# A change to a kernel

A Trainium2 kernel in Tile for eight cores. Each change is traced through the code before it is run; then its result is given, and at the end why.

## The inputs

From the reference program:

~~~python
D_MODEL = 1024
BATCH = 1
SEQ = 1024
DEPTH = 1
CHUNK = 64
A_HEADS = 8
A_EXPAND = 128
A_FDIM = A_HEADS * A_EXPAND
A_IDIM = D_MODEL
A_HEAD_I = A_IDIM // A_HEADS
B_EXPAND = 2
B_INNER = B_EXPAND * D_MODEL
B_HEADDIM = 64
B_HEADS = B_INNER // B_HEADDIM
B_GROUPS = 4
B_HG = B_HEADS // B_GROUPS
B_STATE = 128
B_CONV = 4
B_CONV_DIM = B_INNER + 2 * B_GROUPS * B_STATE
D_FF = -(-8 * D_MODEL // (3 * 256)) * 256
ALPHA = (2.0 * DEPTH) ** 0.25
BETA = (8.0 * DEPTH) ** -0.25
LN_EPS = 1e-5
RMS_EPS = 1e-6
IN_SPLITS = (A_FDIM, A_FDIM, A_IDIM, A_IDIM, B_INNER, B_CONV_DIM, B_HEADS, D_MODEL, D_MODEL)
IN_DIM = sum(IN_SPLITS)
kernel_name = "hybrid_hgrn2_mamba2_deepnorm_adaln"
F32 = jnp.float32
_first_inputs = setup_float32
_narrow_inputs = setup_float32
~~~

The reference program's inputs, by name, type and shape, before any split over the cores:

~~~text
x: bfloat16 [1, 1024, 1024]
c: bfloat16 [1, 1024]
w_ada: bfloat16 [1, 1024, 6144]
b_ada: bfloat16 [1, 6144]
w_in: bfloat16 [1, 1024, 11296]
hgrn_lb: bfloat16 [2, 1024]
hgrn_gnorm: bfloat16 [1, 128]
ssm_conv_w: bfloat16 [1, 4, 3072]
ssm_conv_b: bfloat16 [1, 3072]
ssm_dt_bias: bfloat16 [1, 32]
ssm_a_log: bfloat16 [1, 32]
ssm_d: bfloat16 [1, 32]
ssm_norm: bfloat16 [1, 2048]
w_branch_a: bfloat16 [1, 1024, 1024]
w_branch_b: bfloat16 [1, 2048, 1024]
w_o: bfloat16 [1, 1024, 1024]
ln1_g: bfloat16 [1, 1024]
ln1_b: bfloat16 [1, 1024]
w_ffn_gate: bfloat16 [1, 1024, 2816]
w_ffn_up: bfloat16 [1, 1024, 2816]
w_ffn_down: bfloat16 [1, 2816, 1024]
ln2_g: bfloat16 [1, 1024]
ln2_b: bfloat16 [1, 1024]
~~~

## The kernel

This version passes the check below.

~~~python
import concourse.bass as bass
from concourse import mybir
from concourse.libnrt import ArmIdentity
from concourse.replica_groups import get_dma_mask_from_physical
from concourse.kernels.custom_comms.operand import DstId, remote_transfer
BF = mybir.dt.bfloat16
F32 = mybir.dt.float32
AF = mybir.ActivationFunctionType
OP = mybir.AluOpType
ENG = mybir.EngineType
ALL = [list(range(8))]
by_logical = {a.logical: a.pa for a in (ArmIdentity(k, n=128) for k in range(128))}
ALPHA = 2.0 ** 0.25
KB = 1024
def input_shard_spec():
    return {}
def bc(ap, axis, n):
    a = ap.unsqueeze(axis)
    s = list(a.shape)
    s[axis] = n
    return a.to_broadcast(s)
def kernel(tc, ins, outs):
    with tc.psum_pool(name="ps", bufs=2) as ps, tc.sbuf_pool(name="P", bufs=1) as P, \
            tc.sbuf_pool(name="R", bufs=1) as R, tc.manual_schedule(engines={ENG.Activation, ENG.Pool}):
        body(tc, ins, outs, ps, P, R)
def body(tc, ins, outs, ps, P, R):
    nc = tc.nc
    pid = nc.partition_id()
    V, S, G, T = nc.vector, nc.scalar, nc.gpsimd, nc.tensor
    w_in = ins["w_in"][0].rearrange("(k p) c -> p k c", p=128)
    w_ada = ins["w_ada"][0].rearrange("(k p) c -> p k c", p=128)
    x_in = ins["x"][0]
    grp = pid // 2
    def pj(shape, dt=F32):
        return ps.tile(shape, dt, name="pj", tag="pj", bufs=3)
    def hg(shape, dt=F32):
        return ps.tile(shape, dt, name="hg", tag="hg", bufs=2)
    def ma(shape, dt=F32):
        return ps.tile(shape, dt, name="ma", tag="ma", bufs=3)
    class Region:
        def __init__(self, start):
            self.at = start
        def __call__(self, shape, dt, name, bufs=1):
            n = 4 if dt == F32 else 2
            for d in shape[1:]:
                n *= d
            n = (n + 31) // 32 * 32
            t = [R.tile(shape, dt, name=f"{name}{b}", offset=self.at + b * n) for b in range(bufs)]
            self.at += n * bufs
            return t[0] if bufs == 1 else t
    stream = []
    def load(out, in_, depth=4):
        d = nc.sync.dma_start(out=out, in_=in_)
        if len(stream) >= depth:
            tc.add_manual_dep(d.ins, stream[-depth].ins.name,
                              mybir.DependencyInfo(mybir.DependencyClass.Sync, mybir.DependencyReason.DATA),
                              reason="bounded prefetch")
        stream.append(d)
        return d
    A0, B0, C0 = 0, 60 * KB, 101 * KB + 512
    ra, rb_, rc = Region(A0 + 2 * KB), Region(B0), Region(C0)
    def order(later, earlier):
        tc.add_manual_dep(later.ins, earlier.ins.name,
                          mybir.DependencyInfo(mybir.DependencyClass.NoSync, mybir.DependencyReason.SCHED_ONLY),
                          reason="engine order")
    seq = []
    def D(inst):
        if seq:
            order(inst, seq[-1])
        seq.append(inst)
        return inst
    KALL = 41 * KB + 512
    re_ = Region(C0)
    rt = Region(A0 + 48 * KB)
    grow_d = nc.dram_tensor("grow_d", (32, 128), BF).ap()
    S.preload_act_table_set("silu_and_others")
    cT = P.tile([128, 8], BF, name="cT")
    load(cT[:], ins["c"][0].rearrange("(k p) -> p k", p=128))
    wada = re_([128, 8, 256], BF, "wada")
    xt = [re_([128, 1024], BF, f"xt{i}") for i in range(8)]
    load(xt[0][:], x_in[0:128])
    xo = P.tile([128, 1024], BF, name="xo")
    load(xo[:], x_in[bass.ds(pid * 128, 128), :])
    wadb = R.tile([128, 8, 512], BF, name="wadb", offset=A0 + KALL)
    offa, offb = pid * 256, pid * 512 + 2048
    load(wada[:], w_ada[:, :, bass.ds(offa, 256)])
    bada = P.tile([128, 6], BF, name="bada")
    nc.sync.dma_start(out=bada[:, 0:2], in_=ins["b_ada"][0, bass.ds(offa, 256)].rearrange("(s p) -> p s", p=128))
    nc.sync.dma_start(out=bada[:, 2:6], in_=ins["b_ada"][0, bass.ds(offb, 512)].rearrange("(s p) -> p s", p=128))
    for i in (1, 2):
        load(xt[i][:], x_in[i * 128:(i + 1) * 128], 6)
    identf = P.tile([128, 128], F32, name="identf")
    G.memset(identf[:], 1.0)
    G.affine_select(out=identf[:], in_=identf[:], pattern=[[1, 128]], compare_op=OP.is_equal, fill=0.0, base=0, channel_multiplier=-1)
    ident = P.tile([128, 128], BF, name="ident")
    V.tensor_copy(ident[:], identf[:])
    tri = P.tile([128, 128], BF, name="tri")
    G.memset(tri[:], 1.0)
    G.affine_select(out=tri[:], in_=tri[:], pattern=[[1, 128]], compare_op=OP.is_ge, fill=0.0, base=0, channel_multiplier=-1)
    low = P.tile([128, 128], BF, name="low")
    G.memset(low[:], 1.0)
    G.affine_select(out=low[:], in_=low[:], pattern=[[-1, 128]], compare_op=OP.is_ge, fill=0.0, base=-1, channel_multiplier=1)
    zer = P.tile([128, 128], BF, name="zer")
    V.memset(zer[:], 0.0)
    ones4 = P.tile([128, 4, 128], BF, name="ones")
    V.memset(ones4[:], 1.0)
    ones = ones4[:, 0, :]
    mhalf = P.tile([128, 4], F32, name="mhalf")
    V.memset(mhalf[:], -0.5)
    rmask = R.tile([128, 1024], BF, name="rmask", offset=A0)
    V.memset(rmask[:], 1.0)
    V.memset(rmask[:].rearrange("p (c t) -> p c t", c=8)[:, :, 0:1], 0.0)
    cond = P.tile([128, 8], BF, name="cond")
    S.activation(cond[:], cT[:], AF.Silu)
    last_mm = [None]
    def modulation(w, lo, n, tag, pre=None):
        m = P.tile([128, 8, n + 2 * (pre is not None)], F32, name=f"mod{tag}")
        with tc.collective(replica_groups=ALL, shared_outs=[m[:]], sems=1) as cc:
            own = P.tile([128, m.shape[2]], F32, name=f"mown{tag}")
            if pre:
                pre(own)
            columns(w, lo, n, own)
            inc = cc.remote_dma_broadcast_einops(m[:], own[:], remote_sem=cc.sems[0], repeat="R P F -> S P R F")
            cc.wait_inc(cc.sems[0], inc, acquire=[m[:]])
        return m
    own_done = [None]
    def columns(w, lo, n, own):
        mp = ma([128, n])
        for i in range(n):
            for k in range(8):
                last_mm[0] = T.matmul(mp[:, i:i + 1], w[:, k, i * 128:i * 128 + 128], cond[:, k:k + 1], start=(k == 0), stop=(k == 7))
        own_done[0] = V.tensor_tensor(own[:, 0:n], mp[:], bada[:, lo:lo + n], op=OP.add)
    def keep_warm(n, after):
        p = hg([128, 512])
        for _ in range(n):
            mm = T.matmul(p[:], zer[:], ones4[:].rearrange("p a b -> p (a b)"), start=True, stop=True)
            if after is not None:
                order(mm, after)
        return mm
    def own_stats(own):
        sto = P.tile([128, 2, 6], F32, name="sto")
        for h in range(2):
            D(V.bn_stats(sto[:, h, :], xo[:, h * 512:h * 512 + 512]))
        D(V.bn_aggr(own[:, 2:4], sto[:].rearrange("p a b -> p (a b)")))
        D(V.tensor_scalar_add(own[:, 3:4], own[:, 3:4], 1e-5))
        G.tensor_tensor(own[:, 3:4], own[:, 3:4], mhalf[:, 0:1], op=OP.pow)
    warm = keep_warm(9, None)
    moda = modulation(wada, 0, 2, "a", own_stats)
    keep_warm(6, last_mm[0])
    scp = P.tile([128, 2, 8], F32, name="scp")
    def sh1(k):
        return moda[:, k // 2, k % 2:k % 2 + 1]
    def load_x(i):
        d = load(xt[i][:], x_in[i * 128:(i + 1) * 128], 6)
        tc.add_manual_dep(d.ins, own_done[0].ins.name,
                          mybir.DependencyInfo(mybir.DependencyClass.Sync, mybir.DependencyReason.DATA),
                          reason="exchange first")
    load_x(3)
    load_x(4)
    load_x(5)
    def load_cols(reg, name, off, n):
        t = reg([128, 8, n], BF, name)
        load(t[:], w_in[:, :, bass.ds(off, n)])
        return t
    w_f = load_cols(ra, "w_f", pid * 128 + 1024, 128)
    load_x(6)
    load_x(7)
    w_q = load_cols(ra, "w_q", pid * 128, 128)
    w_id = ra([128, 8, 132], BF, "w_id")
    load(w_id[:, :, 0:128], w_in[:, :, bass.ds(pid * 128 + 2048, 128)])
    load(w_id[:, :, 128:132], w_in[:, :, bass.ds(pid * 4 + 9216, 4)])
    lbr = P.tile([128, 2], BF, name="lbr")
    nc.scalar.dma_start(out=lbr[:], in_=ins["hgrn_lb"][:, bass.ds(pid * 128, 128)].rearrange("r p -> p r"))
    dtb = P.tile([128, 4], BF, name="dtb")
    nc.scalar.dma_start(out=dtb[:], in_=ins["ssm_dt_bias"][0, bass.ds(pid * 4, 4)].partition_broadcast(128))
    alog = P.tile([128, 4], BF, name="alog")
    nc.scalar.dma_start(out=alog[:], in_=ins["ssm_a_log"][0, bass.ds(pid * 4, 4)].partition_broadcast(128))
    bc_off = (pid % 2) * 512 + grp * 128
    w_bc = load_cols(rb_, "w_bc", bc_off + 8192, 128)
    cw = P.tile([128, 3, 4], BF, name="cw")
    cb = P.tile([128, 3], BF, name="cb")
    gn = P.tile([128, 1], BF, name="gn")
    dsk = P.tile([128, 2], BF, name="dsk")
    nw = P.tile([128, 16], BF, name="nw")
    cwv, cbv = ins["ssm_conv_w"][0], ins["ssm_conv_b"][0]
    load(cw[:, 2], cwv[:, bass.ds(bc_off + 2048, 128)].rearrange("k p -> p k"), 6)
    load(cb[:, 2:3], cbv[bass.ds(bc_off + 2048, 128)].rearrange("(p o) -> p o", o=1), 6)
    w_x = load_cols(rb_, "w_x", pid * 256 + 6144, 256)
    load(wadb[:], w_ada[:, :, bass.ds(offb, 512)])
    for j in range(2):
        load(cw[:, j], cwv[:, bass.ds(pid * 256 + j * 128, 128)].rearrange("k p -> p k"), 6)
    load(cb[:, 0:2], cbv[bass.ds(pid * 256, 256)].rearrange("(j p) -> p j", p=128), 6)
    load(gn[:], ins["hgrn_gnorm"][0].rearrange("(p o) -> p o", o=1), 6)
    for j in range(2):
        for hh in range(2):
            load(dsk[hh * 64:hh * 64 + 64, j:j + 1],
                 ins["ssm_d"][0, bass.ds(pid * 4 + 2 * j + hh, 1)].partition_broadcast(64), 6)
    load(nw[:], ins["ssm_norm"][0].rearrange("(k p) -> p k", p=128), 6)
    wo_off = [B0, B0 + 4 * KB]
    w_g = load_cols(rb_, "w_g", pid * 128 + 3072, 128)
    w_z = load_cols(rb_, "w_z", pid * 256 + 4096, 256)
    w_ga = load_cols(rb_, "w_ga", pid * 256 + 9248, 256)
    def finish_stats(st, tag, eps=1e-5):
        mv = P.tile([128, 2], F32, name=f"mv{tag}")
        D(V.bn_aggr(mv[:], st[:].rearrange("p a b -> p (a b)")))
        rs = P.tile([128, 1], F32, name=f"rs{tag}")
        D(V.tensor_scalar_add(rs[:], mv[:, 1:2], eps))
        G.tensor_tensor(rs[:], rs[:], mhalf[:, 0:1], op=OP.pow)
        return mv[:, 0:1], rs
    def half_stats(srcs, tag):
        st = P.tile([128, len(srcs), 6], F32, name=f"bs{tag}")
        for h in range(len(srcs)):
            D(V.bn_stats(st[:, h, :], srcs[h]))
        return st
    uT = [rb_([128, 8, 512], BF, f"uT{h}") for h in range(2)]
    xn = [re_([128, 1024], BF, f"xn{i}") for i in range(8)]
    utp = {}
    tr = [None]
    pre = [(w_f, pj([128, 512])), (w_q, pj([128, 512]))]
    early = [(n, k) for n in range(2) for k in range(8)]
    def utrans(hf, k):
        tp = utp[hf, k] = (ma if k % 2 else hg)([128, 512], BF)
        for i in range(4):
            tr[0] = T.transpose(tp[:, i * 128:(i + 1) * 128], xn[hf * 4 + i][:, k * 128:(k + 1) * 128], ident[:])
    def uevict(hf, k, act):
        utrans(hf, k)
        tp = utp[hf, k]
        if act:
            S.activation(uT[hf][:, k, :], tp[:], AF.Identity, scale=scp[:, 0, k:k + 1], bias=sh1(k))
        else:
            D(V.tensor_scalar(uT[hf][:, k, :], tp[:], scp[:, 0, k:k + 1], sh1(k), op0=OP.mult, op1=OP.add))
    nmr = P.tile([128, 8], F32, name="nmr")
    def xnorm(i, act=False):
        if act:
            S.activation(xn[i][:], xt[i][:], AF.Identity, scale=moda[:, i, 3:4], bias=nmr[:, i:i + 1])
        else:
            D(V.tensor_scalar(xn[i][:], xt[i][:], moda[:, i, 2:3], moda[:, i, 3:4], op0=OP.subtract, op1=OP.mult))
    D(V.scalar_tensor_tensor(nmr[:], moda[:, :, 2], -1.0, moda[:, :, 3], op0=OP.mult, op1=OP.mult))
    xnorm(0)
    xnorm(1, True)
    xnorm(2)
    xnorm(3)
    D(V.tensor_scalar_add(scp[:, 0].rearrange("p (r b) -> p r b", b=2), moda[:, 4:8, 0:2], 1.0))
    G.tensor_scalar(xn[5][:], xt[5][:], moda[:, 5, 2:3], moda[:, 5, 3:4], op0=OP.subtract, op1=OP.mult)
    for k in range(8):
        uevict(0, k, k % 2)
    xnorm(4)
    xnorm(6)
    xnorm(7)
    def ahead(n):
        for _ in range(min(n, len(early))):
            n_, k_ = early.pop(0)
            w, p = pre[n_]
            order(T.matmul(p[:], w[:, k_, :], uT[0][:, k_, :], start=(k_ == 0), stop=(k_ == 7)), tr[0])
    ahead(4)
    for k in range(8):
        uevict(1, k, k % 2)
        ahead(2)
    ahead(16)
    start_done = seq[-1]
    def proj(w, lo, cons, pool=pj, after=None, first=None):
        for hf in range(2):
            if hf == 0 and first is not None:
                cons(hf, first, slice(0, 512))
                continue
            p = pool([128, 512])
            for k in range(8):
                mm = T.matmul(p[:], w[:, k, lo:lo + 128], uT[hf][:, k, :], start=(k == 0), stop=(k == 7))
                if after is not None:
                    order(mm, after)
            cons(hf, p, slice(hf * 512, hf * 512 + 512))
    lm = P.tile([128, 4], F32, name="lm")
    V.tensor_tensor(lm[:, 0:1], lbr[:, 0:1], lbr[:, 1:2], op=OP.max)
    V.tensor_scalar(lm[:, 1:3], lbr[:], lm[:, 0:1], None, op0=OP.subtract)
    th = ra([128, 1024], F32, "th")
    proj(w_f, 0, lambda hf, p, s: S.activation(th[:, s], p[:], AF.Tanh, scale=0.5), first=pre[0][1])
    qs = ra([128, 1024], BF, "qs")
    proj(w_q, 0, lambda hf, p, s: S.activation(qs[:, s], p[:], AF.Silu), first=pre[1][1])
    modb = modulation(wadb, 2, 4, "b")[:].rearrange("p r b -> p (r b)")
    sh2 = modb[:, 8:16]
    V.tensor_scalar_add(scp[:, 1], modb[:, 16:24], 1.0)
    kz = R.tile([128, 8, 8, 128], BF, name="Kall", offset=A0 + KALL)
    G.memset(kz[:].rearrange("p c i s -> p (c i s)").bitcast(F32), 0.0)
    Kall = kz
    S.preload_act_table_set("natural_log_exp_and_others")
    le = P.tile([128, 4], F32, name="le")
    S.activation(le[:, 0:2], lm[:, 1:3], AF.Exp)
    ea = P.tile([128, 4], F32, name="ea")
    S.activation(ea[:], alog[:], AF.Exp)
    V.tensor_tensor(le[:, 2:3], le[:, 0:1], le[:, 1:2], op=OP.add)
    V.reciprocal(le[:, 3:4], le[:, 2:3])
    lb = P.tile([128, 1], F32, name="lb")
    V.tensor_tensor(lb[:], le[:, 0:1], le[:, 3:4], op=OP.mult)
    oml = P.tile([128, 1], F32, name="oml")
    V.tensor_tensor(oml[:], le[:, 1:2], le[:, 3:4], op=OP.mult)
    homl = P.tile([128, 1], F32, name="homl")
    V.tensor_scalar_mul(homl[:], oml[:], 0.5)
    V.tensor_scalar(th[:], th[:], 1.0, homl[:], op0=OP.add, op1=OP.mult)
    t32 = ra([128, 1024], F32, "t32", 2)
    gl = t32[0]
    S.activation(gl[:], th[:], AF.Ln, bias=lb[:])
    kk = ra([128, 1024], BF, "kk")
    kk_done = V.tensor_scalar(kk[:], th[:], -1.0, oml[:], op0=OP.mult, op1=OP.add)
    bcum = ra([128, 1024], F32, "bcum")
    V.tensor_tensor_scan(bcum[:], rmask[:], gl[:], 0.0, op0=OP.mult, op1=OP.add)
    vv = rc([128, 8, 128], BF, "vv")
    dtr = P.tile([128, 8, 4], F32, name="dtr")
    for c0 in (0, 3, 6):
        n = min(3, 8 - c0)
        p = pj([128, 3, 132])
        for c in range(c0, c0 + n):
            for k in range(8):
                T.matmul(p[:, c - c0, :], uT[c // 4][:, k, (c % 4) * 128:(c % 4) * 128 + 128], w_id[:, k, :], start=(k == 0), stop=(k == 7))
        V.tensor_tensor(dtr[:, c0:c0 + n, :], p[:, 0:n, 128:132], bc(dtb[:], 1, n), op=OP.add)
        V.tensor_scalar_mul(vv[:, c0:c0 + n, :], p[:, 0:n, 0:128], 128.0 ** -0.5)
    dtf = dtr[:].rearrange("p c h -> p (c h)")
    ab = P.tile([128, 32], F32, name="ab")
    V.scalar_tensor_tensor(ab[:], dtf, -1.0, dtf, op0=OP.mult, op1=OP.min)
    S.activation(ab[:], ab[:], AF.Exp)
    S.activation(ab[:], ab[:], AF.Ln, bias=1.0)
    delta = P.tile([128, 8, 4], F32, name="delta")
    V.scalar_tensor_tensor(delta[:].rearrange("p c h -> p (c h)"), dtf, 0.0, ab[:], op0=OP.max, op1=OP.add)
    nea = P.tile([128, 4], F32, name="nea")
    V.tensor_scalar_mul(nea[:], ea[:], -1.0)
    ab16 = P.tile([128, 8, 4], BF, name="ab16")
    V.tensor_tensor(ab16[:], delta[:], bc(nea[:], 1, 8), op=OP.mult)
    abf = ab16[:].rearrange("p c h -> p (c h)")
    pd = ma([128, 64])
    T.matmul(pd[:, 0:32], low[:], abf, start=True, stop=True)
    T.matmul(pd[:, 32:64], ones, abf, start=True, stop=True)
    dd = P.tile([128, 64], F32, name="dd")
    decs, dl = dd[:, 0:32], dd[:, 32:64]
    dlast = [None]
    TA = rc([128, 4, 128], BF, "TA", 3)
    EE = rc([128, 8, 4, 128], BF, "EE")
    EA = rc([128, 8, 4, 128], BF, "EA")
    def decay_steps(c):
        G.tensor_tensor(TA[c % 3][:], bc(tri[:], 1, 4), bc(ab16[:, c, :], 2, 128), op=OP.mult)
    def decay(c):
        if c >= 3:
            decay_steps(c)
        tf = TA[c % 3][:].rearrange("p h t -> p (h t)")
        p = ma([128, 512])
        dlast[0] = T.matmul(p[:], low[:], tf, start=True, stop=True)
        S.activation(EE[:, c].rearrange("p h t -> p (h t)"), p[:], AF.Exp)
        if c:
            p = ma([128, 512])
            dlast[0] = T.matmul(p[:], ones, tf, start=True, stop=True)
            S.activation(EA[:, c].rearrange("p h t -> p (h t)"), p[:], AF.Exp)
    wo_off += [rb_.at, rb_.at + 4 * KB]
    xr = [rb_([128, 1028], BF, f"xr{j}") for j in range(3)]
    cwf = P.tile([128, 3, 4], F32, name="cwf")
    cbf = P.tile([128, 3], F32, name="cbf")
    dw = rb_([128, 3, 4, 128], BF, "dw")
    def conv(j, hf):
        p = pj([128, 512])
        for t in range(4):
            T.matmul(p[:], dw[:, j, t, :], xr[j][:, hf * 512 + t + 1:hf * 512 + t + 513], start=(t == 0), stop=(t == 3))
        return p
    def raw(j, w, lo):
        V.memset(xr[j][:, 0:4], 0.0)
        proj(w, lo, lambda hf, p, s: V.tensor_copy(xr[j][:, 4 + hf * 512:4 + hf * 512 + 512], p[:]))
    order(V.tensor_copy(cwf[:, 2], cw[:, 2]), kk_done)
    order(V.tensor_copy(cbf[:, 2:3], cb[:, 2:3]), kk_done)
    for t in range(4):
        V.tensor_scalar_mul(dw[:, 2, t, :], ident[:], cwf[:, 2, t:t + 1])
    raw(2, w_bc, 0)
    bco = rc([128, 1024], BF, "bco")
    for hf in range(2):
        S.activation(bco[:, hf * 512:hf * 512 + 512], conv(2, hf)[:], AF.Identity, bias=cbf[:, 2:3])
    over = Region(rc.at)
    bcall = R.tile([128, 8, 1024], BF, name="bcall", offset=rc.at)
    rc.at += 16 * KB
    b3 = bcum[:].rearrange("p (a s) -> p a s", s=16)
    b4 = bcum[:].rearrange("p (c t) -> p c t", c=8)
    refs = ra([128, 64], F32, "refs")
    V.tensor_copy(refs[:], b3[:, :, 7])
    d1 = t32[1]
    V.tensor_tensor(d1[:].rearrange("p (a s) -> p a s", s=16), b3, bc(refs[:], 2, 16), op=OP.subtract)
    t16 = ra([128, 1024], BF, "t16", 3)
    eq, ek, eb = t16
    S.activation(dd[:], pd[:], AF.Exp)
    S.activation(ek[:], d1[:], AF.Exp, scale=-1.0)
    Kd = ra([128, 8, 8, 16], BF, "Kd")
    V.tensor_tensor(Kd[:].rearrange("p c i s -> p (c i s)"), ek[:], kk[:], op=OP.mult)
    Edf = ra([128, 8, 8, 8], F32, "Edf")
    r3 = refs[:].rearrange("p (c i) -> p c i", c=8)
    for c in range(2):
        decay_steps(c)
    G.tensor_tensor(Edf[:], bc(r3, 3, 8), bc(r3, 2, 8), op=OP.subtract)
    G.tensor_scalar_min(Edf[:], Edf[:], 0.0)
    decay_steps(2)
    with tc.collective(replica_groups=ALL, shared_outs=[bcall[:]], sems=1) as cc:
        inc = cc.remote_dma_broadcast_einops(bcall[:], bco[:], remote_sem=cc.sems[0], repeat="R P F -> S P R F")
        cc.wait_inc(cc.sems[0], inc, acquire=[bcall[:]])
    Ee = ra([128, 8, 8, 8], BF, "Ee")
    S.activation(eq[:], d1[:], AF.Exp)
    def raw_half(j, lo, hf):
        p = pj([128, 512])
        for k in range(8):
            order(T.matmul(p[:], w_x[:, k, lo:lo + 128], uT[hf][:, k, :], start=(k == 0), stop=(k == 7)), dlast[0])
        V.tensor_copy(xr[j][:, 4 + hf * 512:4 + hf * 512 + 512], p[:])
    for j in range(2):
        V.memset(xr[j][:, 0:4], 0.0)
    decay(0)
    raw_half(0, 0, 0)
    S.activation(Ee[:], Edf[:], AF.Exp)
    decay(1)
    raw_half(0, 0, 1)
    dec = P.tile([128, 8], F32, name="dec")
    S.activation(dec[:], b4[:, :, 127], AF.Exp)
    Q = ra([128, 1024], BF, "Q")
    assert ra.at <= A0 + KALL, ra.at
    ra.at = A0 + KALL + 16 * KB
    V.tensor_tensor(Q[:], eq[:], qs[:], op=OP.mult)
    d2 = t32[0]
    V.tensor_tensor(d2[:].rearrange("p (c t) -> p c t", c=8), bc(b4[:, :, 127], 2, 128), b4, op=OP.subtract)
    el = t16[1]
    S.activation(el[:], d2[:], AF.Exp)
    S.activation(eb[:], bcum[:], AF.Exp)
    for i in range(8):
        V.tensor_tensor(Kall[:, :, i, 0:16 * (i + 1)].rearrange("p c (j s) -> p c j s", s=16),
                        Kd[:, :, 0:i + 1, :], bc(Ee[:, :, i, 0:i + 1], 3, 16), op=OP.mult)
    Kh = ra([128, 1024], BF, "Kh")
    V.tensor_tensor(Kh[:], el[:], kk[:], op=OP.mult)
    Qh = rc([128, 1024], BF, "Qh")
    V.tensor_tensor(Qh[:], eb[:], qs[:], op=OP.mult)
    for c in range(2, 8):
        decay(c)
        if c < 4:
            raw_half(1, 128, c - 2)
        if c == 4:
            before_scores = dlast[0]
    A = rc([128, 8, 128], BF, "A")
    for hf in range(2):
        p = hg([128, 4, 128])
        for c in range(4):
            for i in range(8):
                t0 = (hf * 4 + c) * 128 + i * 16
                mm = T.matmul(p[:, c, i * 16:i * 16 + 16], Kall[:, hf * 4 + c, i, :], Q[:, t0:t0 + 16], start=True, stop=True)
                if c == i == 0:
                    order(mm, before_scores)
        V.tensor_tensor(A[:, hf * 4:hf * 4 + 4, :], p[:], bc(tri[:], 1, 4), op=OP.mult)
    KhT = rc([128, 8, 128], BF, "KhT")
    for hf in range(2):
        p = hg([128, 4, 128], BF)
        for c in range(4):
            T.transpose(p[:, c, :], Kh[:, (hf * 4 + c) * 128:(hf * 4 + c + 1) * 128], ident[:])
        V.tensor_copy(KhT[:, hf * 4:hf * 4 + 4, :], p[:])
    St = rc([128, 128], F32, "St", 2)
    Sb = rc([128, 8, 128], BF, "Sb")
    for c in range(7):
        p = hg([128, 128])
        T.matmul(p[:], KhT[:, c, :], vv[:, c, :], start=True, stop=True)
        if c == 0:
            V.tensor_copy(St[1][:], p[:])
        else:
            V.scalar_tensor_tensor(St[(c + 1) % 2][:], St[c % 2][:], dec[:, c:c + 1], p[:], op0=OP.mult, op1=OP.add)
        V.tensor_copy(Sb[:, c + 1, :], St[(c + 1) % 2][:])
    gp = ma([32, 128])
    T.matmul(gp[:], modb, identf[:], start=True, stop=True)
    g16 = P.tile([32, 128], BF, name="g16")
    V.tensor_scalar_mul(g16[:], gp[:], 1.0 / ALPHA)
    growb = P.tile([128, 2, 1024], BF, name="growb")
    nc.sync.dma_start(out=grow_d[:, :], in_=g16[:])
    for s in range(2):
        nc.sync.dma_start(out=growb[:, s, :], in_=grow_d[s * 24:s * 24 + 8, :].flatten().partition_broadcast(128))
    order(V.tensor_copy(cwf[:, 0:2], cw[:, 0:2]), kk_done)
    order(V.tensor_copy(cbf[:, 0:2], cb[:, 0:2]), kk_done)
    for j in range(2):
        for t in range(4):
            V.tensor_scalar_mul(dw[:, j, t, :], ident[:], cwf[:, j, t:t + 1])
    S.preload_act_table_set("silu_and_others")
    xs = [rc([128, 1024], BF, f"xs{j}") for j in range(4)]
    for j in range(2):
        S.activation(xs[2 + j][:], bcall[:, bass.ds(grp * 2 + j, 1), :].rearrange("p a t -> p (a t)"), AF.Silu)
    for j in range(2):
        for hf in range(2):
            S.activation(xs[j][:, hf * 512:hf * 512 + 512], conv(j, hf)[:], AF.Silu, bias=cbf[:, j:j + 1])
    BT, CT = xs[2], xs[3]
    def rowscale(sums, mul, tag, p, n=4, after=None):
        r = P.tile([128, n], F32, name=f"rsc{tag}")
        V.tensor_scalar(r[:], sums, mul, 1e-6, op0=OP.mult, op1=OP.add)
        rb = P.tile([128, n], BF, name=f"rsb{tag}")
        G.tensor_tensor(rb[:], r[:], mhalf[:, 0:n], op=OP.pow)
        for c in range(n):
            mm = T.matmul(p[:, c, :], rb[:, c:c + 1].to_broadcast([128, 128]), ident[:], start=True, stop=True)
            if after is not None:
                order(mm, after)
        return mm if after is not None else p
    def a2a(cc, sem, dst, src):
        d, s_ = dst[:].rearrange("p s a t -> p s (a t)"), src[:].rearrange("p s a t -> p s (a t)")
        inc = cc.remote_dma_broadcast_einops(d, s_, remote_sem=sem, rearrange="R P S F -> S P R F")
        return lambda: cc.wait_inc(sem, inc, acquire=[d])
    Bt = rc([128, 8, 128], BF, "Bt")
    cbm = rc([128, 8, 128], BF, "cbm")
    for hf in range(2):
        p = ma([128, 4, 128], BF)
        p2 = ma([128, 4, 128])
        for c4 in range(4):
            sl = slice((hf * 4 + c4) * 128, (hf * 4 + c4 + 1) * 128)
            T.transpose(p[:, c4, :], BT[:, sl], ident[:])
            T.matmul(p2[:, c4, :], BT[:, sl], CT[:, sl], start=True, stop=True)
        V.tensor_copy(Bt[:, hf * 4:hf * 4 + 4, :], p[:])
        V.tensor_tensor(cbm[:, hf * 4:hf * 4 + 4, :], p2[:], bc(tri[:], 1, 4), op=OP.mult)
    xdt = over([128, 8, 4, 64], BF, "xdt")
    xst = over([128, 8, 4, 64], BF, "xst")
    for c in range(8):
        p = ma([128, 256], BF)
        for j in range(2):
            T.transpose(p[:, j * 128:(j + 1) * 128], xs[j][:, c * 128:(c + 1) * 128], ident[:])
        V.tensor_tensor(xdt[:, c], p[:].rearrange("p (h q) -> p h q", h=4), bc(delta[:, c, :], 2, 64), op=OP.mult)
        G.tensor_tensor(xst[:, c], xdt[:, c], bc(decs[:, c * 4:c * 4 + 4], 2, 64), op=OP.mult)
    sb = over([128, 8, 256], BF, "sb")
    st = rt([128, 256], F32, "st", 4)
    stt = rc([128, 256], F32, "stt", 2)
    def chain(c):
        p = ma([128, 256])
        T.matmul(p[:], Bt[:, c, :], xst[:, c].rearrange("p h q -> p (h q)"), start=True, stop=True)
        cur = st[(c + 1) % 4]
        if c == 0:
            V.tensor_copy(cur[:], p[:])
        else:
            tmp, prev = stt[c % 2], st[c % 4]
            V.tensor_tensor(tmp[:].rearrange("p (h q) -> p h q", h=4), prev[:].rearrange("p (h q) -> p h q", h=4), bc(dl[:, c * 4:c * 4 + 4], 2, 64), op=OP.mult)
            V.tensor_tensor(cur[:], tmp[:], p[:], op=OP.add)
        G.tensor_copy(sb[:, c + 1, :], cur[:])
    for c in range(4):
        chain(c)
    sg = rc([128, 1024], BF, "sg")
    proj(w_g, 0, lambda hf, p, s: S.activation(sg[:, s], p[:], AF.Silu))
    sendA = rc([128, 8, 1, 128], BF, "sendA")
    gnf = P.tile([128, 1], F32, name="gnf")
    order(V.tensor_copy(gnf[:], gn[:]), kk_done)
    sq = rt([128, 512], BF, "sq", 2)
    yg = rt([128, 512], BF, "yg", 2)
    for hf in range(2):
        p = hg([128, 4, 128])
        for c4 in range(4):
            c = hf * 4 + c4
            T.matmul(p[:, c4, :], vv[:, c, :], A[:, c, :], start=True, stop=(c == 0))
            if c:
                T.matmul(p[:, c4, :], Sb[:, c, :], Qh[:, c * 128:(c + 1) * 128], start=False, stop=True)
        pf = p[:].rearrange("p c t -> p (c t)")
        S.activation(sq[hf][:], pf, AF.Square)
        p2 = ma([128, 4])
        for c in range(4):
            T.matmul(p2[:, c:c + 1], sq[hf][:, c * 128:c * 128 + 128], ones4[:, 0, 0:1], start=True, stop=True)
        p3 = rowscale(p2[:], 1.0 / 128, f"h{hf}", ma([128, 4, 128]))
        V.scalar_tensor_tensor(yg[hf][:], pf, gnf[:], sg[:, hf * 512:hf * 512 + 512], op0=OP.mult, op1=OP.mult)
        V.tensor_tensor(sendA[:, hf * 4:hf * 4 + 4, 0, :], yg[hf][:].rearrange("p (c t) -> p c t", c=4), p3[:], op=OP.mult)
    recvA = P.tile([128, 8, 1, 128], BF, name="recvA")
    recvG = P.tile([128, 8, 2, 128], BF, name="recvG")
    recv2 = P.tile([128, 8, 2, 128], BF, name="recv2")
    with tc.collective(replica_groups=ALL, shared_outs=[t[:].rearrange("p s a t -> p s (a t)") for t in (recvA, recv2, recvG)], sems=3) as cc:
        got_a = a2a(cc, cc.sems[0], recvA, sendA)
        for c in range(4, 7):
            chain(c)
        zs = [rc([128, 1024], BF, f"zs{j}") for j in range(2)]
        for j in range(2):
            proj(w_z, j * 128, lambda hf, p, s: S.activation(zs[j][:, s], p[:], AF.Silu))
        for c in range(8):
            V.tensor_tensor(EE[:, c], EE[:, c], bc(cbm[:, c, :], 1, 4), op=OP.mult)
            if c:
                V.tensor_tensor(EA[:, c], EA[:, c], bc(CT[:, c * 128:(c + 1) * 128], 1, 4), op=OP.mult)
        yB = over([128, 8, 2, 128], BF, "yB")
        yt = rc([128, 512], BF, "yt", 2)
        dskf = P.tile([128, 2], F32, name="dskf")
        order(V.tensor_copy(dskf[:], dsk[:]), kk_done)
        for hf in range(2):
            yp = [pj([128, 512]) for _ in range(2)]
            for c4 in range(4):
                c = hf * 4 + c4
                for h in range(4):
                    o = yp[h // 2][(h % 2) * 64:(h % 2) * 64 + 64, c4 * 128:(c4 + 1) * 128]
                    ylmm = T.matmul(o, xdt[:, c, h, :], EE[:, c, h, :], start=True, stop=(c == 0))
                    if c:
                        ylmm = T.matmul(o, sb[:, c, h * 64:(h + 1) * 64], EA[:, c, h, :], start=False, stop=True)
            for j in range(2):
                V.scalar_tensor_tensor(yt[j][:], xs[j][:, hf * 512:hf * 512 + 512], dskf[:, j:j + 1], yp[j][:], op0=OP.mult, op1=OP.add)
                ylast = V.tensor_tensor(yB[:, hf * 4:hf * 4 + 4, j, :], yt[j][:].rearrange("p (c t) -> p c t", c=4),
                                zs[j][:, hf * 512:hf * 512 + 512].rearrange("p (c t) -> p c t", c=4), op=OP.mult)
        got_2 = a2a(cc, cc.sems[1], recv2, yB)
        sendG = rc([128, 8, 2, 128], BF, "sendG")
        gt = rt([128, 512], F32, "gt", 2)
        for j in range(2):
            def fin(hf, p, s):
                g = gt[hf]
                S.activation(g[:], p[:], AF.Tanh, scale=0.5)
                V.tensor_scalar(sendG[:, hf * 4:hf * 4 + 4, j, :], g[:].rearrange("p (c t) -> p c t", c=4), 0.5, 0.5, op0=OP.mult, op1=OP.add)
            proj(w_ga, j * 128, fin, hg, ylmm if j else None)
        got_g = a2a(cc, cc.sems[2], recvG, sendG)
        got_a()
        got_2()
        la, lbg, lc = Region(A0), Region(B0), Region(C0)
        wa_s = ins["w_branch_a"][0].rearrange("(k p) c -> p k c", p=128)
        wb_s = ins["w_branch_b"][0].rearrange("(k p) c -> p k c", p=128)
        wo_s = ins["w_o"][0].rearrange("(k p) c -> p k c", p=128)
        wa = [la([128, 2, 1024], BF, f"wa{k}") for k in range(4)]
        wb = [la([128, 2, 1024], BF, f"wb{k}") for k in range(8)]
        seq.clear()
        wo = [R.tile([128, 2, 1024], BF, name=f"wo{k}", offset=wo_off[k]) for k in range(4)]
        spare = [B0 + 8 * KB + 4 * KB * i for i in range(6)]
        assert wo_off[2] >= spare[5] + 4 * KB and wo_off[3] + 4 * KB <= C0, (wo_off, spare)
        for k in range(4):
            load(wa[k][:], wa_s[:, 2 * k:2 * k + 2], 3)
        for k in range(8):
            load(wb[k][:], wb_s[:, 2 * k:2 * k + 2], 3)
        for k in range(4):
            load(wo[k][:], wo_s[:, 2 * k:2 * k + 2], 3)
        rows = {}
        for n in ["ln1_g", "ln1_b", "ln2_g", "ln2_b"]:
            rows[n] = lc([128, 1024], BF, n)
            load(rows[n][:], ins[n][0].partition_broadcast(128))
        sqb = lc([128, 16, 128], BF, "sqb")
        yn = lc([128, 16, 128], BF, "yn")
        yw = lc([128, 16, 128], BF, "yw")
        mT = lc([128, 8, 128], BF, "mT")
        mab = lc([128, 4, 128], F32, "mab", 2)
        r1 = lc([128, 1024], F32, "r1")
        x1 = lc([128, 1024], F32, "x1")
        xh = lc([128, 1024], BF, "xh")
        u2 = lc([128, 8, 128], BF, "u2")
        sg2 = lc([128, 2, 128], BF, "sg2", 2)
        hT = lc([128, 2, 128], BF, "hT", 2)
        of = lc([128, 1024], BF, "of")
        axh = lc([128, 1024], BF, "axh")
        NB = 11
        TOP = lc.at
        wg_s = ins["w_ffn_gate"][0].rearrange("(k p) c -> p k c", p=128)
        wu_s = ins["w_ffn_up"][0].rearrange("(k p) c -> p k c", p=128)
        wd_s = ins["w_ffn_down"][0].rearrange("(k p) c -> p k c", p=128)
        slots = []
        slots += spare
        slots += [A0 + 48 * KB + 4 * KB * i for i in range(3)]
        while lc.at + 4 * KB <= 186 * KB:
            slots.append(lc.at)
            lc.at += 4 * KB
        slots += [A0 + 4 * KB * i for i in range(12)] + wo_off
        blocks = []
        for b in range(NB):
            t = []
            for i, (nm, sh, src) in enumerate((("wg", [128, 8, 256], wg_s[:, :, b * 256:(b + 1) * 256]),
                                               ("wu", [128, 8, 256], wu_s[:, :, b * 256:(b + 1) * 256]),
                                               ("wd", [128, 2, 1024], wd_s[:, 2 * b:2 * b + 2, :]))):
                w = R.tile(sh, BF, name=f"{nm}{b}", offset=slots[3 * b + i])
                load(w[:], src, 3)
                t.append(w)
            blocks.append(t)
        yb16 = recv2[:].rearrange("p r a t -> p (r a) t")
        nwf = P.tile([128, 16], F32, name="nwf")
        order(V.tensor_copy(nwf[:], nw[:]), kk_done)
        for j in range(16):
            S.activation(yw[:, j, :], yb16[:, j, :], AF.Identity, scale=nwf[:, j:j + 1])
        ps_sum = [ma([128, 1]), ma([128, 1]), hg([128, 1]), hg([128, 1])]
        for g in range(4):
            gs = slice(4 * g, 4 * g + 4)
            V.tensor_tensor(sqb[:, gs], yb16[:, gs], yb16[:, gs], op=OP.mult)
            for j in range(4):
                mm = T.matmul(ps_sum[g][:], sqb[:, g * 4 + j, :], ones4[:, 0, 0:1], start=(j == 0), stop=(j == 3))
                if g == j == 0:
                    first_sum = mm
        sums = mm
        sums0 = first_sum
        pas = [pj([128, 4, 128]) for _ in range(2)]
        def branch_a(i, after):
            for k in range(8):
                mm = T.matmul(pas[i // 4][:, i % 4, :], wa[k // 2][:, k % 2, i * 128:i * 128 + 128], recvA[:, k, 0, :], start=(k == 0), stop=(k == 7))
                if after is not None:
                    order(mm, after)
            if i % 4 == 3:
                S.activation(mab[i // 4][:], pas[i // 4][:], AF.Identity)
            return mm
        for i in range(7):
            mm = branch_a(i, sums if i > 4 else None)
            if i == 4:
                order(sums0, mm)
        ps_row = [ma([128, 1, 128]), ma([128, 1, 128]), hg([128, 1, 128]), hg([128, 1, 128])]
        pbs = [pj([128, 4, 128]) for _ in range(2)]
        for q in range(2):
            T.matmul(pbs[q][:].rearrange("p a b -> p (a b)"), zer[:], ones4[:].rearrange("p a b -> p (a b)"), start=True, stop=False)
        def branch(groups, m, after=None):
            mc = m * 128
            for k in (4 * g + i for g in groups for i in range(4)):
                mm = T.matmul(pbs[m // 4][:, m % 4, :], wb[k // 2][:, k % 2, mc:mc + 128], yn[:, k, :], start=False, stop=(k == 15 and m % 4 == 3))
                if after is not None:
                    order(mm, after)
            return mm
        def normed(g, after):
            row = rowscale(ps_sum[g][:], 1.0 / 512, f"b{g}", ps_row[g], 1, after)
            gs = slice(4 * g, 4 * g + 4)
            return row, V.tensor_tensor(yn[:, gs], yw[:, gs], ps_row[g][:].to_broadcast([128, 4, 128]), op=OP.mult)
        row0, _ = normed(0, mm)
        branch_a(7, row0)
        row = None
        for g in range(2):
            for m in range(8):
                mm = branch((g,), m, row if m == 4 else None)
                if m == 3:
                    row, ynlast = normed(g + 1, mm)
                    if g:
                        row, ynlast = normed(3, row)
        for k in range(4):
            order(V.tensor_tensor(wo[k][:], wo[k][:], bc(growb[:, 0, :], 1, 2), op=OP.mult), ylast if k < 2 else ynlast)
        got_g()
        for q in range(2):
            mq = mab[q][:].rearrange("p (r a) t -> p r a t", a=2)
            order(V.tensor_tensor(mq, mq, recvG[:, q * 2:q * 2 + 2, :, :], op=OP.mult), ynlast)
        for q in range(2):
            for m in range(4):
                branch((2, 3), q * 4 + m)
            pb = pbs[q]
            mb = r1[:, q * 512:q * 512 + 512].rearrange("p (m t) -> p m t", m=4)
            mul = V.tensor_tensor(mb.rearrange("p (r a) t -> p r a t", a=2), pb[:].rearrange("p (r a) t -> p r a t", a=2), recvG[:, 4 + q * 2:6 + q * 2, :, :], op=OP.mult)
            if q:
                order(mul, madd)
            madd = V.tensor_tensor(mT[:, q * 4:q * 4 + 4, :], mab[q][:], mb, op=OP.add)
    def ln_rows(acc, gr, br, out, tmp, pieces):
        mu, rs = finish_stats(half_stats([p[:] for p, _, _ in acc], out.name), out.name, 1e-5 / ALPHA ** 2)
        def first(a, n):
            src = next(p[:, a - b:a - b + n] for p, b, w in acc if b <= a < b + w)
            D(V.scalar_tensor_tensor(tmp[:, a:a + n], src, mu, gr[:, a:a + n], op0=OP.subtract, op1=OP.mult))
        def second(a, n):
            D(V.scalar_tensor_tensor(out[:, a:a + n], tmp[:, a:a + n], rs[:], br[:, a:a + n], op0=OP.mult, op1=OP.add))
        for f, a, n in pieces(first, second):
            f(a, n)
    hps = [(pj([128, 512]), 0, 512), (pj([128, 256]), 512, 256), (ma([128, 256]), 768, 256)]
    for p, a, n in hps:
        T.matmul(p[:], ident[:], xo[:, a:a + n], start=True, stop=False)
    for k0 in (0, 4):
        for p, a, n in hps:
            for k in range(k0, k0 + 4):
                wlast = T.matmul(p[:], mT[:, k, :], wo[k // 2][:, k % 2, a:a + n], start=False, stop=(k == 7))
    keep_warm(22, wlast)
    stc = P.tile([128, 2, 6], F32, name="stc")
    ln_rows(hps, rows["ln1_g"], rows["ln1_b"], x1, r1, lambda f, g: ((f, 0, 512), (f, 512, 256), (f, 768, 256), (g, 0, 512), (g, 512, 512)))
    for q in range(2):
        D(V.bn_stats(stc[:, q, :], x1[:, q * 512:q * 512 + 512]))
    mu, rs = finish_stats(stc, "c")
    for q in range(4):
        sl = slice(q * 256, q * 256 + 256)
        D(V.tensor_scalar(xh[:, sl], x1[:, sl], mu, rs[:], op0=OP.subtract, op1=OP.mult))
    tps = [hg([128, 4, 128], BF), ma([128, 4, 128], BF)]
    for k in range(8):
        T.transpose(tps[k // 4][:, k % 4, :], xh[:, k * 128:(k + 1) * 128], ident[:])
    for k in range(8):
        if k < 3:
            S.activation(u2[:, k, :], tps[0][:, k, :], AF.Identity, scale=scp[:, 1, k:k + 1], bias=sh2[:, k:k + 1])
        else:
            D(V.tensor_scalar(u2[:, k, :], tps[k // 4][:, k % 4, :], scp[:, 1, k:k + 1], sh2[:, k:k + 1], op0=OP.mult, op1=OP.add))
    yps = [(pj([128, n]), a, n) for a, n in ((0, 512), (512, 256), (768, 256))]
    ffprev = V.tensor_copy(axh[:], x1[:])
    D(ffprev)
    for b in range(NB):
        wg, wu, wd = blocks[b]
        pg = hg([128, 2, 128])
        pu = ma([128, 2, 128])
        last = b == NB - 1
        for m, (w, p) in (((m, wp) for m in range(2) for wp in ((wg, pg), (wu, pu))) if last else
                          ((m, wp) for wp in ((wg, pg), (wu, pu)) for m in range(2))):
            for k in range(8):
                mm = T.matmul(p[:, m, :], w[:, k, m * 128:m * 128 + 128], u2[:, k, :], start=(k == 0), stop=(k == 7))
        for ms in ((slice(0, 1), slice(1, 2)) if last else (slice(0, 2),)):
            S.activation(sg2[b % 2][:, ms], pg[:, ms], AF.Silu)
            hlast = V.tensor_tensor(hT[b % 2][:, ms], sg2[b % 2][:, ms], pu[:, ms], op=OP.mult)
        if b == NB - 2:
            held = (hT[b % 2], wd)
        wds = V.tensor_tensor(wd[:], wd[:], bc(growb[:, 1, :], 1, 2), op=OP.mult)
        order(wds, ffprev)
        ffprev = hlast
        if b == 1:
            for p, a, n in yps:
                T.matmul(p[:], ident[:], axh[:, a:a + n], start=False, stop=False)
        if b == NB - 2:
            continue
        todo = [(hT[b % 2], wd, b, m, y) for m in range(2) for y in yps]
        if last:
            todo = [(*held, NB - 2, m, y) for m in range(2) for y in yps] + todo
        for h, w, bb, m, (p, a, n) in todo:
            i = T.matmul(p[:], h[:, m, :], w[:, m, a:a + n], start=(bb == 0 and m == 0), stop=(bb == NB - 1 and m == 1))
            if last:
                order(i, mm)
                mm = i
    PIECES = tuple((256 * i, 256) for i in range(4))
    oreg = Region(B0 + 8 * KB)
    oall = [oreg([128, 8, n], BF, f"oall{a}") for a, n in PIECES]
    for o in oall:
        G.memset(o[:].rearrange("p r d -> p (r d)").bitcast(F32), 0.0)
    ov = outs[0][0].rearrange("(r p) d -> p r d", p=128)
    with tc.collective(replica_groups=ALL, shared_outs=[o[:] for o in oall], sems=4) as cc:
        seq.clear()
        ln_rows(yps, rows["ln2_g"], rows["ln2_b"], of, r1, lambda f, g: [(h, a, n) for h, i in ((f, 0), (f, 1), (g, 0), (g, 1), (f, 2), (g, 2), (f, 3), (g, 3)) for a, n in PIECES[i:i + 1]])
        for arm in tc.SwitchCoreId([ENG.Pool], n=128):
            rank = arm.logical % 8
            base = arm.logical - rank
            if rank:
                pa = by_logical[base]
                mask = get_dma_mask_from_physical(arm.pa.phys, pa.phys)
                for i, (a, n) in enumerate(PIECES):
                    cc.remote_dma_fused([remote_transfer(
                        dst_ids=[DstId(rid=pa.rid, pnc=pa.pnc)], dma_engine_mask=mask, remote_sem=cc.sems[i].sem,
                        src=of[:, a:a + n], dst=oall[i][:, rank, :])])
            else:
                cc.wait_entry_barrier(synchronizes=[])
                n = sum(bin(get_dma_mask_from_physical(by_logical[base + r].phys, arm.pa.phys)).count("1") for r in range(1, 8))
                for i in range(4):
                    cc.wait_inc(cc.sems[i], n, acquire=[oall[i][:]])
    def store(i):
        a, n = PIECES[i]
        nc.sync.dma_start(out=ov[:, 1:8, a:a + n], in_=oall[i][:, 1:8, :])
    nc.sync.dma_start(out=ov[:, 0, 0:512], in_=of[:, 0:512])
    store(0)
    nc.sync.dma_start(out=ov[:, 0, 512:1024], in_=of[:, 512:1024])
    for i in range(1, 4):
        store(i)
~~~

## The check

Each version is built for the chip and then run in the instruction-level simulator with its race detector on. The run must end, and the outputs must be finite and agree with the reference within bounds. A version can fail by a data race, a semaphore race, a deadlock, NaN or inf, wrong values, a read of memory that it has not written, or a refusal by the build. The simulator fills memory that was never written with NaN and refuses most reads of bytes that still belong to an earlier tile. Tile gives a tile its slot at its first write; tiles of one tag take their slots in the order in which the code first writes them, while other ready work may be reordered; a deadlock over slots is found when the kernel is built. The race detector takes semaphore waits and drains, with what follows from them, as order. Queue order serves between TensorE's matmuls and transposes, except in the row-tile case below; on another engine it does not order a compute instruction's write after an earlier compute instruction's read, whatever the distance. It also counts as data races, when nothing orders them, two engines on one PSUM bank and 32-partition quadrant, reads included; two matmuls from different row tiles of one tiling mode into one bank and quadrant; and two Pool instructions in which different Q7 cores both read or both write the same 16 partitions, the cores being counted from each operand's start partition. A wait on an engine's compute instruction covers its earlier compute instructions. Most reads of SBUF or PSUM bytes last written under another tensor's name are refused, padding included.

## Change 1, to the kernel above

~~~diff
--- before.py
+++ after.py
@@ -63,6 +63,7 @@
         tc.add_manual_dep(later.ins, earlier.ins.name,
                           mybir.DependencyInfo(mybir.DependencyClass.NoSync, mybir.DependencyReason.SCHED_ONLY),
                           reason="engine order")
+        return later
     seq = []
     def D(inst):
         if seq:
@@ -157,14 +158,13 @@
                           reason="exchange first")
     load_x(3)
     load_x(4)
-    load_x(5)
     def load_cols(reg, name, off, n):
         t = reg([128, 8, n], BF, name)
         load(t[:], w_in[:, :, bass.ds(off, n)])
         return t
     w_f = load_cols(ra, "w_f", pid * 128 + 1024, 128)
-    load_x(6)
-    load_x(7)
+    for i in (5, 6, 7):
+        load_x(i)
     w_q = load_cols(ra, "w_q", pid * 128, 128)
     w_id = ra([128, 8, 132], BF, "w_id")
     load(w_id[:, :, 0:128], w_in[:, :, bass.ds(pid * 128 + 2048, 128)])
@@ -218,17 +218,26 @@
     tr = [None]
     pre = [(w_f, pj([128, 512])), (w_q, pj([128, 512]))]
     early = [(n, k) for n in range(2) for k in range(8)]
-    def utrans(hf, k):
-        tp = utp[hf, k] = (ma if k % 2 else hg)([128, 512], BF)
-        for i in range(4):
-            tr[0] = T.transpose(tp[:, i * 128:(i + 1) * 128], xn[hf * 4 + i][:, k * 128:(k + 1) * 128], ident[:])
+    def utrans(hf, k, parts=range(4)):
+        if (hf, k) not in utp:
+            utp[hf, k] = (ma if (k + hf) % 2 else hg)([128, 512], BF)
+        for i in parts:
+            tr[0] = chain_mm(T.transpose(utp[hf, k][:, i * 128:(i + 1) * 128], xn[hf * 4 + i][:, k * 128:(k + 1) * 128], ident[:]))
+    def chain_mm(mm):
+        if tr[0] is not None:
+            order(mm, tr[0])
+        return mm
     def uevict(hf, k, act):
-        utrans(hf, k)
         tp = utp[hf, k]
         if act:
             S.activation(uT[hf][:, k, :], tp[:], AF.Identity, scale=scp[:, 0, k:k + 1], bias=sh1(k))
         else:
             D(V.tensor_scalar(uT[hf][:, k, :], tp[:], scp[:, 0, k:k + 1], sh1(k), op0=OP.mult, op1=OP.add))
+    def ahead(n):
+        for _ in range(min(n, len(early))):
+            n_, k_ = early.pop(0)
+            w, p = pre[n_]
+            tr[0] = chain_mm(T.matmul(p[:], w[:, k_, :], uT[0][:, k_, :], start=(k_ == 0), stop=(k_ == 7)))
     nmr = P.tile([128, 8], F32, name="nmr")
     def xnorm(i, act=False):
         if act:
@@ -241,21 +250,25 @@
     xnorm(2)
     xnorm(3)
     D(V.tensor_scalar_add(scp[:, 0].rearrange("p (r b) -> p r b", b=2), moda[:, 4:8, 0:2], 1.0))
-    G.tensor_scalar(xn[5][:], xt[5][:], moda[:, 5, 2:3], moda[:, 5, 3:4], op0=OP.subtract, op1=OP.mult)
     for k in range(8):
-        uevict(0, k, k % 2)
+        utrans(0, k)
+        uevict(0, k, k in (1, 3, 5))
+        if k == 7:
+            ahead(3)
     xnorm(4)
+    xnorm(5)
     xnorm(6)
     xnorm(7)
-    def ahead(n):
-        for _ in range(min(n, len(early))):
-            n_, k_ = early.pop(0)
-            w, p = pre[n_]
-            order(T.matmul(p[:], w[:, k_, :], uT[0][:, k_, :], start=(k_ == 0), stop=(k_ == 7)), tr[0])
-    ahead(4)
-    for k in range(8):
-        uevict(1, k, k % 2)
+    ahead(5)
+    for k in range(5):
+        utrans(1, k, range(3))
+    for k in range(5):
+        utrans(1, k, (3,))
+        uevict(1, k, k in (1, 3))
+    for k in range(5, 8):
         ahead(2)
+        utrans(1, k)
+        uevict(1, k, k in (5, 7))
     ahead(16)
     start_done = seq[-1]
     def proj(w, lo, cons, pool=pj, after=None, first=None):
~~~

### Trace

1. The diff, hunk by hunk.
 - `order` gains `return later`. No buffer is touched.
 - `load_x(5)` moves behind the `w_f` load, so the stream becomes xt3, xt4, w_f, xt5, xt6, xt7, w_q.
 - `utrans` gains `parts`, creates its PSUM tile once per (hf, k), and picks the tag by `(k + hf) % 2`. All its transposes go through `chain_mm`, which orders each behind `tr[0]`.
 - `uevict` no longer calls `utrans`. `ahead` moves up, and its matmuls join the same chain.
 - xn[5] moves from Pool to Vector, inside the `D` sequence. Half 0 evicts on Scalar for k = 1, 3, 5.
 - Half 1 starts five tiles with parts 0..2, then adds part 3 and evicts. k = 5..7 follow with `ahead(2)` each.

2. New names. `chain_mm` is defined after `utrans` in the same function body, but the first call of `utrans` comes in the half-0 loop, after both. `ahead` now sits before its first call. The later `def chain(c)` is a different name. Earlier callers of `order` ignore the return value. `tr[0]` is None at the first transpose, which `if tr[0] is not None` handles.

3. Can the load stream close a cycle? Indices: cT 0, xt0 1, xo 2, wada 3, xt1 4, xt2 5, xt3 6, xt4 7, w_f 8, xt5 9, xt6 10, xt7 11, w_q 12. w_f has depth 4 and depends on 4 (xt1). xt5, xt6 and xt7 have depth 6 and depend on 3, 4 and 5. w_q depends on 8 (w_f). Each points backward. `load_x` also waits on `own_done[0]`, the Vector add of the first modulation, which needs only wada, cond and bada. None of these loads waits on a transpose, so an ordered matmul that needs w_f or w_q cannot be what that load waits for.

4. PSUM slots: pj 3, hg 2, ma 3, eight banks. A [128,512] bf16 tile is 1 KiB, within one bank.
 - Half 0: k = 0, 2, 4, 6 take hg and k = 1, 3, 5, 7 take ma. Tile k = 4 needs the hg slot of the second `keep_warm` or of k = 0. Eviction 0 is on Vector and needs only transposes already in front in the chain. Tile k = 7 needs ma of k = 1, which Scalar evicts.
 - Half 1: k = 0 gives (0+1)%2 = 1, ma; k = 1 hg; k = 2 ma; k = 3 hg; k = 4 ma. Five tiles are open together before any eviction: 3 ma and 2 hg, exactly the slot counts.
 Is anything else live in those tags? The modulation's `mp` is released after `own_done`, and `keep_warm` tiles have no reader. The half-0 tiles are all evicted by instructions that need nothing from half 1: Scalar 1, 3, 5; Vector 0, 2, 4, 6, 7. The old tag rule `k % 2` would also have given 3 hg and 2 ma, one hg too many; the `(k + hf) % 2` term is what makes it fit.
 - k = 5 takes hg after (1,1) is evicted by Scalar, k = 6 takes ma after (1,0) on Vector, k = 7 takes hg after (1,3) on Scalar. Those evictions precede in program order and need only part 3 of tiles 0..3.

5. Does the linear TensorE chain conflict with the Vector and Scalar order? Vector `D` runs: xn0, xn2, xn3, scp, evictions 0, 2, 4, 6, 7, xn4, xn5, xn6, xn7, then half-1 evictions 0, 2, 4, 6. Scalar is in program order: xn1, half-0 evictions 1, 3, 5, half-1 evictions 1, 3, 5, 7.
 TensorE: half-0 transposes 0..7, 3 matmuls, 5 matmuls, parts 0..2 of tiles 0..4, part 3 of tiles 0..4, then 2 matmuls and tile 5, and so on. The eight matmuls read uT[0] for k = 0..7, whose last Vector writer is eviction 7, before xn4. Parts 0..2 read xn4, xn5, xn6, and part 3 reads xn7. All these Vector items stand before any half-1 eviction. Every edge points to an earlier item, so no cycle exists.

6. Count of `early`: 16 entries. 3 + 5 = 8 empties w_f; three calls of 2 take six of w_q; `ahead(16)` takes min(16, 2) = 2. `pre[1]` gets k = 0..7 in order with start at 0 and stop at 7. The first pj write is pre[0], the second pre[1], and then the half-1 projection takes the third slot. That agrees with code order. The w_q half-1 projection waits for pre[0] to be read by the Tanh, which depends on nothing later.

7. Could interleaving spoil an accumulation or a tile? The Trainium skill's PSUM page says a 2-byte transpose clears its bank's written bits and never accumulates. The banks of `pre` are in tag pj, apart from hg and ma, so no bits of an open group are cleared. Each transpose writes 128 even, unit-step bf16 columns from a multiple of 256 bytes, so each pair is an aligned word. The four parts cover 0..511, and part 3 only adds columns 384..511. Eviction reads the whole tile after all four parts are written in the code, so Tile's dependency includes part 3. No engine reads a half-1 bank between parts 0..2 and part 3.

8. The moved xn[5]. `D(V.tensor_scalar(xn[i][:], xt[i][:], moda[:, i, 2:3], moda[:, i, 3:4], ...))` uses fp32 [128,1] scalars and SBUF bf16 operands, the same form as xn4. moda is acquired by `cc.wait_inc`, xt5 is written by its load; both are tracked reads. All operands start at partition 0, so the vector page's differing-quadrant hang does not arise.
 Which later tiles lie on those bytes? Relative to C0, xt5 is at 14..16 KiB under EA (written by Scalar), and xn5 at 30..32 KiB under bcall. Bcall's release of xn5 rests on its readers, the TensorE transposes, which follow the Vector write; that reader set is unchanged. The lost Pool wait covered xt5 and moda. Later Pool writes such as kz and TA lie on wadb, wada and xt0, none of them xt5.

9. Eviction engines. k = 7 in half 0 and k = 6 in half 1 on Vector read PSUM with one tensor input and write SBUF. Scalar's form for k = 1, 3, 5 is as written before. Each uT[hf][:, k, :] is written exactly once: k 0..7 in both halves. Scale and bias columns are indexed by k, so values stay the same, apart from xn5's engine and that of the half-0 eviction of k = 7.

10. Weighing. The riskiest new access is the five half-open transposed tiles, which fill all hg and ma slots before xn7 is consumed. It is closed by `(ma if (k + hf) % 2 else hg)` with 3 and 2 slots, together with half-0 evictions that stand earlier on both engines. What remains open is only how the scheduler places unchained work, but slots of a tag go in code order, so nothing later can take one in between. The forecast is that the version passes.

Verdict before the run: it passes the check (chance of passing: 88 in 100).

### Result

The version passed the check.

## Why change 1 passed

A near version deadlocked:

~~~text
concourse.bass_interp.DeadlockException: Deadlock detected!
Tile hg_345 (needed by I-346, InstMatmult from kernel.py::225) is waiting for a slot of tag 'hg' (without tag= or offset=, a tile's tag is its name) of pool 'ps' (bufs=2); all of that tag's slots are held by hg_329, hg_337.
Tile wa00_1292 (needed by I-1308, InstDMACopy from kernel.py::53) is waiting for a slot of tag 'offset=0 bytes=4096 bufs=1 align_bytes=32' of pool 'R' (bufs=1); live tiles on the bytes of that tag's free slots: rmask_151, w_f0_207.
[cut]
~~~

From that version to this one:

~~~diff
--- before.py
+++ after.py
@@ -221,5 +221,5 @@
     def utrans(hf, k, parts=range(4)):
         if (hf, k) not in utp:
-            utp[hf, k] = (ma if k % 2 else hg)([128, 512], BF)
+            utp[hf, k] = (ma if (k + hf) % 2 else hg)([128, 512], BF)
         for i in parts:
             tr[0] = chain_mm(T.transpose(utp[hf, k][:, i * 128:(i + 1) * 128], xn[hf * 4 + i][:, k * 128:(k + 1) * 128], ident[:]))
~~~

The riskiest place is half 1. `for k in range(5): utrans(1, k, range(3))` opens five tiles before any of them is evicted, because part 3 comes later and `chain_mm` keeps the TensorE instructions in that order. Tag `hg` has 2 slots and `ma` has 3, so all five slots are needed and must be split 2 and 3.

In the passing version `(ma if (k + hf) % 2 else hg)` with hf = 1 sends k = 0, 2, 4 to `ma` and k = 1, 3 to `hg`. Half 0 opens and evicts each tile in turn, on edges that point only backward, so its tiles release first.

The near version used `k % 2`, which sends k = 0, 2, 4 to `hg`: three tiles for two slots. Its message has hg_345 waiting while hg_329 and hg_337 hold both slots, likely k = 4 behind k = 0 and 2. Those two can be released only after their part 3 and eviction, which the chain puts behind the first parts of k = 4. The wait on wa00_1292 likely only follows from the stall.

The deciding rule comes from the code's `bufs` counts and from the message: a tile waits until a slot of its tag is free. The deadlock is found at build, so nothing reaches a chip.

The trace in hindsight. The forecast was right. Step 4 decided it: 3 `ma` and 2 `hg` tiles open at once, and the old rule giving 3 `hg`. The near version's message bears this out.

One statement in step 4 is inexact, since it leaves out k = 2: "Tile k = 4 needs the hg slot of the second `keep_warm` or of k = 0". The `hg` tiles come in the order two `keep_warm`, then half 0's k = 0 and k = 2. With two slots, k = 4 needs three of these four released; once both `keep_warm` tiles are gone it waits on k = 0 or k = 2, and `D` puts the eviction of k = 0 first. The conclusion stands.

The load indices, the count of `early` and the offsets of xt5 and xn5 recount correctly. The result settles the doubt left in step 10 about unchained work, for the build and the simulator.

To carry over. When a change opens several tiles of a tag before evicting any and fixes the engine order, count the open tiles per tag against its `bufs`, running the tag-choosing expression for each index and half.
